# Two-layer forward pass: recurrent mixers, MLP, convolutions, product-key experts, final norm

A Trainium2 kernel in Tile, and a series of changes to it. Each change is traced through the code, then its result is given.

The kernel processes 256 tokens as two chunks of 128 rows, each held in `h[c]`, and carries recurrent states and convolution halos from chunk 0 to chunk 1. Each chunk passes through `stage_in`, `stage_mix`, `stage_mlp`, `stage_conv` and `stage_peer`; weights stream over `nc.sync` into ring tiles, PE accumulates in PSUM, and the vector and scalar engines evacuate and transform. In `stage_peer`, 128 gathered rows per token and table come in by indirect DMA, and the second table is summed half on the vector engine and half through PE into `acc`. Semaphores are derived from the recorded reads and writes of each tile, and a reused slot passes on only after every access to its earlier tile. Priorities choose among ready work and add no dependencies.

## The inputs

The reference program's inputs, by name, type and shape:

~~~text
x: float32 [1, 256, 1024]
p: float32 [1, 1, 256, 256]
pre_mix_norm: float32 [1, 1024]
w_in: float32 [1, 1024, 4104]
gdn_conv: float32 [1, 4, 1536]
gdn_a_log: float32 [1, 4]
gdn_dt_bias: float32 [1, 4]
gdn_norm: float32 [1, 128]
hgrn_lb_logits: float32 [1, 512]
hgrn_norm: float32 [1, 128]
w_out: float32 [1, 1024, 1024]
post_mix_norm: float32 [1, 1024]
pre_mlp_norm: float32 [1, 1024]
w_mlp_up: float32 [1, 1024, 4096]
w_mlp_down: float32 [1, 4096, 1024]
post_mlp_norm: float32 [1, 1024]
w_ple_proj: float32 [1, 256, 1024]
ple_norm: float32 [1, 1024]
w_ple_gate: float32 [1, 1024, 1024]
meta_tokens_2: float32 [16, 1024]
norm_mix_g_2: float32 [1, 1024]
w_in_2: float32 [1, 1024, 2560]
sc_conv_w_2: float32 [1, 3, 512]
cf_conv_w_2: float32 [1, 31, 512]
cf_conv_b_2: float32 [1, 512]
cf_ln_g_2: float32 [1, 512]
cf_ln_b_2: float32 [1, 512]
out_norm_g_sc_2: float32 [1, 512]
out_norm_g_cf_2: float32 [1, 512]
w_out_2: float32 [1, 1024, 1024]
norm_ffn_g_2: float32 [1, 1024]
peer_w_q_2: float32 [1, 1024, 2048]
peer_sub_keys_2: float32 [1, 8, 2, 128, 128]
peer_u_2: float32 [1, 16384, 1024]
peer_v_2: float32 [1, 16384, 1024]
final_norm_g_2: float32 [1024]
~~~

## The kernel

This version passes the check below.

~~~python
from contextlib import ExitStack
import concourse.bass as bass
import concourse.tile as tile
from concourse import mybir
from concourse._compat import with_exitstack
import concourse._compat as _compat
def _warn_once_fixed(msg, *args, **kwargs):
    pass
_compat.warn_once_per_call_stack = _warn_once_fixed
_compat.log.warn_once_per_call_stack = _warn_once_fixed
FT = mybir.dt.float32
BF = mybir.dt.bfloat16
I32 = mybir.dt.int32
U32 = mybir.dt.uint32
AF = mybir.ActivationFunctionType
OP = mybir.AluOpType
AX = mybir.AxisListType
P = 128
T = 256
D = 1024
KT = D // P
EPS = 1e-6
NEG = -3.0e38
N_META = 16
TM = T + N_META
DBG = None
MARK = None
@with_exitstack
def body(ctx: ExitStack, tc: tile.TileContext, A, out):
    nc = tc.nc
    V, S, G, PE = nc.vector, nc.scalar, nc.gpsimd, nc.tensor
    def dbg(name, t, view=lambda o: o):
        if DBG is not None and name in DBG:
            nc.sync.dma_start(view(DBG[name]), t)
    def mark(label):
        if MARK is not None:
            MARK.append((nc.next_id(), label))
    def pool(name, bufs=1, side="left"):
        return tc.tile_pool(name=name, bufs=bufs, side=side, reuse_waits="tile")
    consts = ctx.enter_context(pool("consts"))
    resid = ctx.enter_context(pool("resid"))
    def psum(name, bufs, cx=ctx, side="left"):
        return cx.enter_context(tc.tile_pool(name=name, bufs=bufs, side=side, space=bass.MemoryType.PSUM))
    class Stream:
        def __init__(self, name, pmm, ptp=None, small=None, scratch=None, ring=None, xp=None):
            self.pmm, self.ptp, self.small, self.scratch, self.ring, self.xp = pmm, ptp, small, scratch, ring, xp
            self.name = name
        def mm(self, shape=(P, 512)):
            return self.pmm.tile(list(shape), FT, name="mm" + self.name, tag="mm" if self.pmm is not p0tp else "tp")
        def tp(self):
            if self.ptp is None:
                return self.mm((P, 4, P))
            return self.ptp.tile([P, 4, P], FT, name="tp" + self.name, tag="tp")
    def bc(ap, n):
        return bass.AP(tensor=ap.tensor, offset=ap.offset, ap=[[0, P], [1, n]])
    h = []
    for c in range(2):
        t = resid.tile([P, D], FT, name=f"h{c}")
        with tc.high_priority(offset=(600000, 350000)[c]):
            nc.sync.dma_start(t, A["x"][0, c * P:(c + 1) * P, :])
        h.append(t)
    w2p = ctx.enter_context(pool("w2", 3, "right"))
    w1ctx = ctx.enter_context(ExitStack())
    w1p = w1ctx.enter_context(pool("w1", 3, "right"))
    p0tp, p1mm = psum("p0tp", 1), psum("p1mm", 2)
    mixps = ctx.enter_context(ExitStack())
    pg, ph = psum("pg", 2, mixps), psum("ph", 1, mixps)
    p0ctx = ctx.enter_context(ExitStack())
    p0mm = psum("p0mm", 2, p0ctx, "right")
    def load_w(Z, w, c0, n, kt=KT, k0=0):
        t = Z.ring.tile([P, kt, n], FT, name="w", tag="w")
        nc.sync.dma_start(t, w.rearrange("(k p) n -> p k n", p=P)[:, k0:k0 + kt, c0:c0 + n])
        return t
    mark("const")
    ident = consts.tile([P, P], FT, name="ident")
    upper = consts.tile([P, P], FT, name="upper")
    negm = consts.tile([P, P], FT, name="negm")
    lev = consts.tile([P, 8, P], BF, name="lev")
    ones = consts.tile([P, P], FT, name="ones")
    mhalf = consts.tile([P, 8], FT, name="mhalf")
    cols = [consts.tile([P, P], FT, name=f"cols{i}") for i in range(3)]
    iota16 = consts.tile([P, 16], FT, name="iota16")
    adt = consts.tile([P, 8], FT, name="adt")
    gnorm = consts.tile([P, P], FT, name="gnorm")
    hnorm = consts.tile([P, P], FT, name="hnorm")
    at = {}
    with ExitStack() as st:
        st.enter_context(tc.high_priority(offset=500000))
        tp_ = st.enter_context(pool("init"))
        ji = tp_.tile([P, P], I32, name="ji")
        G.iota(ji, pattern=[[1, P]], base=0, channel_multiplier=-1)
        V.tensor_scalar(ident, ji, 0.0, None, op0=OP.is_equal)
        rowsrc = [[("pre_mix_norm", 8), ("gdn_conv", 48)],
                  [("pre_mlp_norm", 8), ("norm_mix_g_2", 8), ("norm_ffn_g_2", 8), ("sc_conv_w_2", 12), ("cf_conv_b_2", 4),
                   ("cf_ln_g_2", 4), ("cf_ln_b_2", 4), ("out_norm_g_sc_2", 4), ("out_norm_g_cf_2", 4),
                   ("hgrn_lb_logits", 4)],
                  [("cf_conv_w_2", 124)]]
        rows = [tp_.tile([P, P], FT, name=f"rows{i}") for i in range(3)]
        for i, part in enumerate(rowsrc):
            V.memset(rows[i], 0.0)
            r = 0
            for name, n in part:
                a = A[name]
                nc.scalar.dma_start(rows[i][r:r + n, :], bass.AP(tensor=a.tensor, offset=a.offset, ap=[[P, n], [1, P]]))
                at[name] = (i, r)
                r += n
            pt = p0tp.tile([P, 4, P], FT, name="ptc", tag="tp")[:, 0, :]
            PE.transpose(pt, rows[i], ident)
            V.tensor_copy(cols[i], pt)
        nc.scalar.dma_start(adt[:, 0:4], bc(A["gdn_a_log"], 4))
        nc.scalar.dma_start(adt[:, 4:8], bc(A["gdn_dt_bias"], 4))
        nc.scalar.dma_start(gnorm, bc(A["gdn_norm"], P))
        nc.scalar.dma_start(hnorm, bc(A["hgrn_norm"], P))
        V.tensor_scalar(upper, ji, 0.0, None, op0=OP.is_ge)
        V.tensor_scalar(negm, upper, 1.0, 1.0e30, op0=OP.subtract, op1=OP.mult)
        strict = tp_.tile([P, P], FT, name="strict")
        V.tensor_scalar(strict, ji, 0.0, None, op0=OP.is_gt)
        ii = tp_.tile([P, P], I32, name="ii")
        jj = tp_.tile([P, P], I32, name="jj")
        G.iota(ii, pattern=[[1, P]], base=0, channel_multiplier=0)
        G.iota(jj, pattern=[[0, P]], base=0, channel_multiplier=1)
        xj = tp_.tile([P, P], I32, name="xj")
        V.tensor_tensor(xj, ii, jj, op=OP.bitwise_xor)
        xf = tp_.tile([P, P], FT, name="xf")
        V.tensor_tensor(xf, xj, strict, op=OP.mult)
        for l in range(8):
            V.tensor_scalar(lev[:, l, :], xf, float(2 ** l) - 0.5, None, op0=OP.is_ge)
        for l in range(7):
            V.tensor_sub(lev[:, l, :], lev[:, l, :], lev[:, l + 1, :])
        V.memset(ones, 1.0)
        V.memset(mhalf, -0.5)
        G.iota(iota16, pattern=[[1, 16]], base=0, channel_multiplier=0, allow_small_or_imprecise_dtypes=True)
    def col(name, i, n=1):
        b, r0 = at[name]
        return cols[b][:, r0 + i:r0 + i + n]
    pr = ctx.enter_context(pool("peer"))
    carry = ctx.enter_context(pool("carry"))
    st = []
    for c in range(2):
        st.append(Stream(str(c), (p0mm, p1mm)[c], (p0tp, None)[c],
                         small=ctx.enter_context(pool(f"small{c}", 2)),
                         scratch=ctx.enter_context(pool(f"scratch{c}", 2 - c)),
                         ring=(w1p, w2p)[c], xp=ctx.enter_context(pool(f"xT{c}", 2 - c))))
    ain = ctx.enter_context(pool("ain", 2))
    aout1 = ctx.enter_context(pool("aout1"))
    mixctx = ctx.enter_context(ExitStack())
    Zg = Stream("g", pg, small=mixctx.enter_context(pool("smallg", 2)))
    Zh = Stream("h", ph, small=mixctx.enter_context(pool("smallh", 2)))
    mixp, mix2 = mixctx.enter_context(pool("mp")), mixctx.enter_context(pool("m2", 2))
    a0ctx = ctx.enter_context(ExitStack())
    aouts = [a0ctx.enter_context(pool("aout0")), aout1]
    def gain(pl, name, tag, n=D):
        t = pl.tile([P, n], FT, name="gain", tag=tag)
        nc.sync.dma_start(t, bc(A[name], n))
        return t
    def rsqrt_of(Z, ss, n, scale, np_=P):
        t = Z.small.tile([P, n], FT, name="rs", tag=f"rs{n}")
        r_ = Z.small.tile([P, n], FT, name="rr", tag=f"rr{n}")
        with tc.high_priority(offset=300000):
            G.tensor_scalar(t[:np_], ss[:np_], scale, EPS, op0=OP.mult, op1=OP.add)
            G.tensor_tensor(r_[:np_], t[:np_], mhalf[:np_, :n], op=OP.pow)
        return r_
    def row_rstd(Z, x, n=D, np_=P):
        jk = Z.scratch.tile([P, n], FT, name="jk", tag="jk")
        ss = Z.small.tile([P, 1], FT, name="ss", tag="ss")
        S.activation(jk[:np_], x, AF.Square, accum_out=ss[:np_])
        return rsqrt_of(Z, ss, 1, 1.0 / n, np_)
    def transpose_in(Z, dst, x, n, g=None, np_=P, c0=0):
        for k0 in range(0, n, 4):
            m = min(4, n - k0)
            pt = Z.tp()
            for k in range(m):
                PE.transpose(pt[:, k, :np_], x[:np_, (k0 + k) * P:(k0 + k + 1) * P], ident[:np_, :np_])
            d = dst[:, k0:k0 + m, c0:c0 + np_]
            if g is None:
                S.copy(d, pt[:, :m, :np_])
            else:
                V.tensor_tensor(d, pt[:, :m, :np_],
                                g[:, k0:k0 + m][:, :, None].to_broadcast([P, m, np_]), op=OP.mult)
    def norm_T(Z, dst, x, gname, np_=P, c0=0):
        r_ = row_rstd(Z, x[:np_], np_=np_)
        xs = Z.scratch.tile([P, D], FT, name="xs", tag="jk")
        V.tensor_scalar(xs[:np_], x[:np_], r_[:np_], None, op0=OP.mult)
        transpose_in(Z, dst, xs, KT, g=col(gname, 0, 8), np_=np_, c0=c0)
    def nat512(Z, xT, w, c0):
        ps = Z.mm()
        for kh in range(2):
            wt = load_w(Z, w, c0, 512, kt=4, k0=kh * 4)
            for k in range(4):
                PE.matmul(ps, xT[:, kh * 4 + k, :], wt[:, k, :], start=kh + k == 0, stop=kh * 4 + k == 7)
        return ps
    def trans_blocks(Z, xT, w, c0, nb, n, evac):
        for b0 in range(0, nb, 2):
            wt = load_w(Z, w, c0 + b0 * P, 2 * P)
            for b in range(2):
                ps = Z.mm()
                for k in range(KT):
                    PE.matmul(ps[:, :n], wt[:, k, b * P:(b + 1) * P], xT[:, k, :n], start=k == 0, stop=k == KT - 1)
                evac(b0 + b, ps[:, :n])
    def post_norm_add(Z, y, c, gt):
        r_ = row_rstd(Z, y)
        V.scalar_tensor_tensor(y, y, r_, gt, op0=OP.mult, op1=OP.mult)
        V.tensor_add(h[c], h[c], y)
    def head4(ap):
        return ap[:, :, None].to_broadcast([P, 4, P])
    def over4(ap):
        return ap[:, None, :].to_broadcast([P, 4, P])
    S1 = carry.tile([P, 4, P], FT, name="S1")
    S1h = carry.tile([P, 4, P], FT, name="S1h")
    halo = carry.tile([P, 12, 3], FT, name="halo")
    uhalo = carry.tile([P, 4, 30], FT, name="uhalo")
    xhalo = carry.tile([P, 4, 2], FT, name="xhalo")
    ea = carry.tile([P, 4], FT, name="ea")
    lb = carry.tile([P, 4], FT, name="lb")
    olb = carry.tile([P, 4], FT, name="olb")
    def stage_in(c):
        mark("stage_in%d" % c)
        o = {}
        Z = st[c]
        if True:
            m2, aout = ain, aouts[c]
            xT = Z.xp.tile([P, KT, P], FT, name="xT", tag="xT")
            norm_T(Z, xT, h[c], "pre_mix_norm")
            w_in = A["w_in"][0]
            cv = aout.tile([P, 3, 4, P], FT, name="cv")
            cur = {}
            def conv(blk, ps):
                q = m2.tile([P, P + 3], FT, name="qkvT")
                if c == 0:
                    V.memset(q[:, 0:3], 0.0)
                else:
                    V.tensor_copy(q[:, 0:3], halo[:, blk, :])
                S.copy(q[:, 3:], ps)
                if c == 0:
                    V.tensor_copy(halo[:, blk, :], q[:, P:])
                y = cv[:, blk // 4, blk % 4, :]
                V.tensor_scalar(y, q[:, 0:P], col("gdn_conv", blk), None, op0=OP.mult)
                for k in range(1, 4):
                    V.scalar_tensor_tensor(y, q[:, k:k + P], col("gdn_conv", k * 12 + blk), y,
                                           op0=OP.mult, op1=OP.add)
                if blk % 4 == 3:
                    S.activation(cv[:, blk // 4], cv[:, blk // 4], AF.Silu)
            trans_blocks(Z, xT, w_in, 0, 12, P, conv)
            o["cv"] = cv
            z = aout.tile([P, 512], FT, name="z")
            ab = aout.tile([P, 8], FT, name="ab")
            for i in (1, 0):
                wt = load_w(Z, w_in, 1536 + 260 * i, 260)
                ps = Z.mm()
                for k in range(KT):
                    PE.matmul(ps[:, :260], xT[:, k, :], wt[:, k, :], start=k == 0, stop=k == KT - 1)
                if i == 0:
                    S.activation(z[:, :260], ps[:, :260], AF.Silu)
                else:
                    V.tensor_copy(ab, ps[:, 252:260])
                    S.activation(z[:, 260:], ps[:, :252], AF.Silu)
            fT = aout.tile([P, 4, P], FT, name="fT")
            trans_blocks(Z, xT, w_in, 2056, 4, P, lambda b, ps: V.tensor_copy(fT[:, b, :], ps))
            qT = aout.tile([P, 4, P], FT, name="qT")
            trans_blocks(Z, xT, w_in, 3080, 4, P, lambda b, ps: S.activation(qT[:, b, :], ps, AF.Silu))
            iN = aout.tile([P, 512], FT, name="iN")
            V.tensor_copy(iN, nat512(Z, xT, w_in, 2568))
            gN = aout.tile([P, 512], FT, name="gN")
            S.activation(gN, nat512(Z, xT, w_in, 3592), AF.Silu)
            o.update(z=z, ab=ab, fT=fT, qT=qT, iN=iN, gN=gN)
        return o
    def gdn(c, a, mp, m2):
        mark("gdn%d" % c)
        cv = a["cv"]
        Z = Zg
        if c == 0:
            S.activation(ea, adt[:, 0:4], AF.Exp)
        beta = mp.tile([P, 4], FT, name="beta")
        S.activation(beta, a["ab"][:, 4:8], AF.Sigmoid)
        t = mp.tile([P, 4], FT, name="sp0")
        V.tensor_add(t, a["ab"][:, 0:4], adt[:, 4:8])
        u = mp.tile([P, 4], FT, name="sp1")
        S.activation(u, t, AF.Abs)
        S.activation(u, u, AF.Exp, scale=-1.0)
        S.activation(u, u, AF.Ln, bias=1.0)
        V.scalar_tensor_tensor(u, t, 0.0, u, op0=OP.max, op1=OP.add)
        gdec = mp.tile([P, 4], FT, name="gdec")
        V.scalar_tensor_tensor(gdec, u, -1.0, ea, op0=OP.mult, op1=OP.mult)
        nat = []
        for s in range(3):
            pt = Z.tp()
            for b in range(4):
                PE.transpose(pt[:, b, :], cv[:, s, b, :], ident)
            if s < 2:
                xn = mp.tile([P, 4, P], FT, name=f"nat{s}", tag=f"nat{s}")
                S.copy(xn, pt)
                sq = m2.tile([P, 4, P], FT, name="sq", tag="t4")
                V.tensor_mul(sq, xn, xn)
                ss = Z.small.tile([P, 4], FT, name="ss4")
                V.tensor_reduce(ss, sq, axis=AX.X, op=OP.add)
                rr = rsqrt_of(Z, ss, 4, 1.0)
                if s == 0:
                    V.tensor_scalar(rr, rr, float(P) ** -0.5, None, op0=OP.mult)
                V.tensor_tensor(xn, xn, head4(rr), op=OP.mult)
            else:
                xn = mp.tile([P, 4, P], FT, name="vb")
                V.tensor_tensor(xn, pt, head4(beta), op=OP.mult)
            nat.append(xn)
        qn, kn, vb = nat
        qkT = []
        for s in range(2):
            pt = Z.tp()
            for b in range(4):
                PE.transpose(pt[:, b, :], nat[s][:, b, :], ident)
            xt_ = mp.tile([P, 4, P], FT, name=f"qk{s}T")
            S.copy(xt_, pt)
            qkT.append(xt_)
        qnT, knT = qkT
        gcR = Z.mm((P, 4, P))
        for b in range(4):
            PE.matmul(gcR[:, b, :], gdec[:, b:b + 1].to_broadcast([P, P]), upper, start=True, stop=True)
        bR = Z.mm((P, 4, P))
        for b in range(4):
            PE.matmul(bR[:, b, :], beta[:, b:b + 1].to_broadcast([P, P]), ident, start=True, stop=True)
        gs = mp.tile([P, 4, P], FT, name="gs")
        S.copy(gs, gcR)
        kbT = m2.tile([P, 4, P], FT, name="kbT", tag="t4")
        V.tensor_tensor(kbT, bR, knT, op=OP.mult)
        gd = m2.tile([P, 4, P], FT, name="gd", tag="t4")
        V.tensor_tensor(gd, gs, over4(ident), op=OP.mult)
        gc = mp.tile([P, 4], FT, name="gc")
        V.tensor_reduce(gc, gd, axis=AX.X, op=OP.add)
        dt = mp.tile([P, 4, P], FT, name="dt")
        for b in range(4):
            V.scalar_tensor_tensor(dt[:, b, :], gs[:, b, :], gc[:, b:b + 1], negm, op0=OP.subtract, op1=OP.min)
        S.activation(dt, dt, AF.Exp)
        kb = Z.mm((P, 4, P))
        for b in range(4):
            PE.matmul(kb[:, b, :], knT[:, b, :], kbT[:, b, :], start=True, stop=True)
        NT = mp.tile([P, 4, P], FT, name="NT")
        V.tensor_tensor(NT, kb, dt, op=OP.mult)
        qk = Z.mm((P, 4, P))
        for b in range(4):
            PE.matmul(qk[:, b, :], knT[:, b, :], qnT[:, b, :], start=True, stop=True)
        qkd = mp.tile([P, 4, P], FT, name="qkd")
        V.tensor_tensor(qkd, qk, dt, op=OP.mult)
        X = m2.tile([P, 4, P], FT, name="X", tag="X")
        nm = m2.tile([P, 4, P], FT, name="nm", tag="nm")
        V.tensor_tensor(nm, NT, over4(lev[:, 0, :]), op=OP.mult)
        V.tensor_tensor(X, over4(ident), nm, op=OP.subtract)
        pt = Z.tp()
        for b in range(4):
            PE.transpose(pt[:, b, :], X[:, b, :], ident)
        Tm = m2.tile([P, 4, P], FT, name="Tm", tag="Tm")
        S.copy(Tm, pt)
        for l in range(1, 7):
            nm = m2.tile([P, 4, P], FT, name="nm", tag="nm")
            V.tensor_tensor(nm, NT, over4(lev[:, l, :]), op=OP.mult)
            py = Z.mm((P, 4, P))
            for b in range(4):
                PE.matmul(py[:, b, :], nm[:, b, :], Tm[:, b, :], start=True, stop=True)
            y = mp.tile([P, 4, P], FT, name="y", tag="y")
            S.copy(y, py)
            pz = Z.mm((P, 4, P))
            for b in range(4):
                PE.matmul(pz[:, b, :], y[:, b, :], X[:, b, :], start=True, stop=True)
            X2 = m2.tile([P, 4, P], FT, name="X", tag="X")
            V.tensor_tensor(X2, X, pz, op=OP.subtract)
            if l < 6:
                pz2 = Z.mm((P, 4, P))
                for b in range(4):
                    PE.matmul(pz2[:, b, :], X[:, b, :], y[:, b, :], start=True, stop=True)
                T2 = m2.tile([P, 4, P], FT, name="Tm", tag="Tm")
                V.tensor_tensor(T2, Tm, pz2, op=OP.subtract)
                Tm = T2
            X = X2
        o = mp.tile([P, 4, P], FT, name="oa", tag="nat0")
        vn = mp.tile([P, 4, P], FT, name="vn", tag="y")
        if c == 0:
            pu = Z.mm((P, 4, P))
            for b in range(4):
                PE.matmul(pu[:, b, :], X[:, b, :], vb[:, b, :], start=True, stop=True)
            S.copy(vn, pu)
            po = Z.mm((P, 4, P))
            for b in range(4):
                PE.matmul(po[:, b, :], qkd[:, b, :], vn[:, b, :], start=True, stop=True)
            V.tensor_copy(o, po)
            kt = mp.tile([P, 4], FT, name="kt")
            V.tensor_tensor(kt, gs[:, :, P - 1], gc, op=OP.subtract)
            S.activation(kt, kt, AF.Exp)
            V.tensor_tensor(kn, kn, head4(kt), op=OP.mult)
            p1 = Z.mm((P, 4, P))
            for b in range(4):
                PE.matmul(p1[:, b, :], kn[:, b, :], vn[:, b, :], start=True, stop=True)
            S.copy(S1, p1)
        else:
            eg = mp.tile([P, 4], FT, name="eg")
            S.activation(eg, gc, AF.Exp)
            V.tensor_mul(eg, eg, beta)
            V.tensor_tensor(kn, kn, head4(eg), op=OP.mult)
            pw = Z.mm((P, 4, P))
            for b in range(4):
                PE.matmul(pw[:, b, :], kn[:, b, :], X[:, b, :], start=True, stop=True)
            wT = m2.tile([P, 4, P], FT, name="wT", tag="Tm")
            V.tensor_scalar(wT, pw, -1.0, None, op0=OP.mult)
            pu = Z.mm((P, 4, P))
            for b in range(4):
                PE.matmul(pu[:, b, :], X[:, b, :], vb[:, b, :], start=True, stop=False)
                PE.matmul(pu[:, b, :], wT[:, b, :], S1[:, b, :], start=False, stop=True)
            S.copy(vn, pu)
            S.activation(gs, gs, AF.Exp)
            qg = m2.tile([P, 4, P], FT, name="qg", tag="t4")
            V.tensor_tensor(qg, qnT, gs, op=OP.mult)
            po = Z.mm((P, 4, P))
            for b in range(4):
                PE.matmul(po[:, b, :], qg[:, b, :], S1[:, b, :], start=True, stop=False)
                PE.matmul(po[:, b, :], qkd[:, b, :], vn[:, b, :], start=False, stop=True)
            V.tensor_copy(o, po)
        return o
    def hgrn(c, a, mp, m2):
        mark("hgrn%d" % c)
        Z = Zh
        fT, qT, iN = a["fT"], a["qT"], a["iN"]
        if c == 0:
            lgt = col("hgrn_lb_logits", 0, 4)
            V.tensor_sub(lb, lgt, lgt)
            S.activation(lb, lb, AF.Exp)
            lr = mp.tile([P, 4], FT, name="lr")
            V.reciprocal(lr, lb)
            V.tensor_mul(lb, lb, lr)
            V.tensor_sub(lb, lb, lb)
            V.tensor_scalar(olb, lb, -1.0, 1.0, op0=OP.mult, op1=OP.add)
        kT = mp.tile([P, 4, P], FT, name="kT")
        S.activation(kT, fT, AF.Sigmoid, scale=-1.0)
        V.tensor_tensor(kT, kT, head4(olb), op=OP.mult)
        ca = mp.tile([P, 4, P], FT, name="ca")
        cc = mp.tile([P, 4, P], FT, name="cc", tag="cc")
        X_ = mp.tile([P, 4, P], FT, name="Xh")
        Q_ = mp.tile([P, 4, P], FT, name="Qh")
        S.activation(X_, fT, AF.Abs)
        S.activation(X_, X_, AF.Exp, scale=-1.0)
        S.activation(X_, X_, AF.Ln, bias=1.0)
        V.scalar_tensor_tensor(ca, fT, 0.0, X_, op0=OP.min, op1=OP.subtract)
        K_ = fT
        V.tensor_scalar(K_, fT, -1.0, 80.0, op0=OP.mult, op1=OP.min)
        S.activation(K_, K_, AF.Exp)
        V.tensor_tensor(K_, K_, head4(lb), op=OP.mult)
        S.activation(X_, K_, AF.Ln, bias=1.0)
        V.tensor_add(ca, ca, X_)
        V.memset(cc, 0.0)
        att = mp.tile([P, 4, P], FT, name="att")
        pa = Z.mm((P, 4, P))
        for b in range(4):
            PE.matmul(pa[:, b, :], kT[:, b, :], qT[:, b, :], start=True, stop=True)
        V.tensor_tensor(att, pa, over4(ident), op=OP.mult)
        for l in range(7):
            s = 1 << l
            def halves(t):
                v_ = t.rearrange("p h (n two s) -> p (h n) two s", two=2, s=s)
                return v_[:, :, 0, :], v_[:, :, 1, :]
            aL, aR = halves(ca)
            cL, cR = halves(cc)
            xL, xR = halves(X_)
            S.activation(xL, cL, AF.Exp)
            S.activation(xR, aR, AF.Exp)
            V.tensor_mul(Q_, qT, X_)
            V.tensor_mul(K_, kT, X_)
            pa = Z.mm((P, 4, P))
            for b in range(4):
                PE.matmul(pa[:, b, :], K_[:, b, :], Q_[:, b, :], start=True, stop=True)
            V.copy_predicated(att, over4(lev[:, l, :]).bitcast(mybir.dt.uint16), pa)
            n = 4 * P // (2 * s)
            V.tensor_tensor(cL, cL, aR[:, :, s - 1:s].to_broadcast([P, n, s]), op=OP.add)
            V.tensor_tensor(aR, aR, aL[:, :, s - 1:s].to_broadcast([P, n, s]), op=OP.add)
        o = mp.tile([P, 4, P], FT, name="ob", tag="cc")
        if c == 0:
            S.activation(X_, cc, AF.Exp)
            V.tensor_mul(K_, kT, X_)
            pt = Z.tp()
            for b in range(4):
                PE.transpose(pt[:, b, :], K_[:, b, :], ident)
            ksn = mp.tile([P, 4, P], FT, name="ksn", tag="Xh")
            S.copy(ksn, pt)
            p1 = Z.mm((P, 4, P))
            for b in range(4):
                PE.matmul(p1[:, b, :], ksn[:, b, :], iN[:, b * P:(b + 1) * P], start=True, stop=True)
            S.copy(S1h, p1)
        else:
            S.activation(X_, ca, AF.Exp)
            V.tensor_mul(Q_, qT, X_)
        po = Z.mm((P, 4, P))
        for b in range(4):
            PE.matmul(po[:, b, :], att[:, b, :], iN[:, b * P:(b + 1) * P], start=True, stop=c == 0)
            if c == 1:
                PE.matmul(po[:, b, :], Q_[:, b, :], S1h[:, b, :], start=False, stop=True)
        V.tensor_copy(o, po)
        return o
    def stage_mix(c, a):
        rows_ = slice(c * P, (c + 1) * P)
        mixT = st[c].xp.tile([P, KT, P], FT, name="mixT", tag="xT")
        for i in range(2):
            o = (gdn, hgrn)[i](c, a, mixp, mix2)
            mark("gn%d.%d" % (c, i))
            Z, gt, wn = ((Zg, a["z"], gnorm), (Zh, a["gN"], hnorm))[i]
            dbg(("oa_raw", "ob_raw")[i], o, lambda o: o[rows_].rearrange("p (h d) -> p h d", h=4))
            sq = mix2.tile([P, 4, P], FT, name="sq", tag=("t4", "t4h")[i], bufs=2 - i)
            V.tensor_mul(sq, o, o)
            ss = Z.small.tile([P, 4], FT, name="ss4")
            V.tensor_reduce(ss, sq, axis=AX.X, op=OP.add)
            rr = rsqrt_of(Z, ss, 4, 1.0 / P)
            V.tensor_tensor(o, o, head4(rr), op=OP.mult)
            V.tensor_tensor(o, o, over4(wn), op=OP.mult)
            V.tensor_tensor(o, o, gt.rearrange("p (h d) -> p h d", h=4), op=OP.mult)
            dbg("mix", o, lambda q: q[rows_, i * 512:(i + 1) * 512].rearrange("p (h d) -> p h d", h=4))
            transpose_in(Z, mixT[:, i * 4:(i + 1) * 4, :], o.rearrange("p h d -> p (h d)"), 4)
        return mixT
    def stage_mlp(c, mixT):
        mark("stage_mlp%d" % c)
        Z = st[c]
        rows_ = slice(c * P, (c + 1) * P)
        with ExitStack() as mx:
            mp = mx.enter_context(pool("mlp"))
            m2 = mx.enter_context(pool("mlp2", 2))
            m1 = mp
            gt = gain(m1, "post_mix_norm", "gb")
            y = mp.tile([P, D], FT, name="y", tag="y")
            for n in range(2):
                S.copy(y[:, n * 512:(n + 1) * 512], nat512(Z, mixT, A["w_out"][0], n * 512))
            post_norm_add(Z, y, c, gt)
            dbg("h1", h[c], lambda o: o[rows_])
            xT = Z.xp.tile([P, KT, P], FT, name="xT", tag="xT")
            norm_T(Z, xT, h[c], "pre_mlp_norm")
            uT = mp.tile([P, 32, P], FT, name="uT")
            def relu2(b, ps):
                r_ = m2.tile([P, P], FT, name="relu")
                S.activation(r_, ps, AF.Relu)
                V.tensor_mul(uT[:, b, :], r_, r_)
            mark("up%d" % c)
            trans_blocks(Z, xT, A["w_mlp_up"][0], 0, 32, P, relu2)
            acc = [Z.mm() for i in range(2)]
            mark("down%d" % c)
            for kc in range(16):
                wt = load_w(Z, A["w_mlp_down"][0], 0, D, kt=2, k0=kc * 2)
                for k in range(2):
                    kk = kc * 2 + k
                    for n in range(2):
                        PE.matmul(acc[n], uT[:, kk, :], wt[:, k, n * 512:(n + 1) * 512], start=kk == 0, stop=kk == 31)
            y = mp.tile([P, D], FT, name="y", tag="y")
            for n in range(2):
                S.copy(y[:, n * 512:(n + 1) * 512], acc[n])
            gt = gain(m1, "post_mlp_norm", "gb")
            post_norm_add(Z, y, c, gt)
            dbg("h2", h[c], lambda o: o[rows_])
            mark("ple%d" % c)
            gt = gain(m1, "ple_norm", "gb")
            pn = mp.tile([P, 2 * P], FT, name="pn")
            nc.sync.dma_start(pn, A["p"][0, 0, rows_, :])
            pT = mp.tile([P, 2, P], FT, name="pT")
            transpose_in(Z, pT, pn, 2)
            wt = load_w(Z, A["w_ple_proj"][0], 0, D, kt=2)
            e = mp.tile([P, D], FT, name="e", tag="y")
            for n in range(2):
                ps = Z.mm()
                for k in range(2):
                    PE.matmul(ps, pT[:, k, :], wt[:, k, n * 512:(n + 1) * 512], start=k == 0, stop=k == 1)
                S.copy(e[:, n * 512:(n + 1) * 512], ps)
            r_ = row_rstd(Z, e)
            V.scalar_tensor_tensor(e, e, r_, gt, op0=OP.mult, op1=OP.mult)
            xT = Z.xp.tile([P, KT, P], FT, name="xT", tag="xT")
            transpose_in(Z, xT, h[c], KT)
            for n in range(2):
                ns = slice(n * 512, (n + 1) * 512)
                sg = m1.tile([P, 512], FT, name="sg")
                S.activation(sg, nat512(Z, xT, A["w_ple_gate"][0], n * 512), AF.Sigmoid)
                V.tensor_mul(sg, sg, e[:, ns])
                V.tensor_add(h[c][:, ns], h[c][:, ns], sg)
            dbg("h3", h[c], lambda o: o[rows_])
    def stage_conv(c):
        mark("stage_conv%d" % c)
        Z = st[c]
        rows_ = slice(c * P, (c + 1) * P)
        M = N_META if c == 0 else 0
        W = P + M
        with ExitStack() as mx:
            mp = mx.enter_context(pool("cv"))
            m2 = mx.enter_context(pool("cv2", 2))
            x2 = mp.tile([P, KT, W], FT, name="x2")
            if c == 0:
                mt = mp.tile([P, D], FT, name="mt")
                nc.sync.dma_start(mt[:N_META], A["meta_tokens_2"])
                norm_T(Z, x2, mt, "norm_mix_g_2", np_=N_META, c0=0)
            norm_T(Z, x2, h[c], "norm_mix_g_2", c0=M)
            w2 = A["w_in_2"][0]
            uc = mp.tile([P, 4, 30 + P], FT, name="uc")
            if c == 0:
                V.memset(uc[:, :, :14], 0.0)
            else:
                V.tensor_copy(uc[:, :, :30], uhalo)
            sg = mp.tile([P, 4, W], FT, name="sgg")
            trans_blocks(Z, x2, w2, 2048, 4, W, lambda b, ps: S.activation(sg[:, b, :], ps, AF.Sigmoid))
            cf = mp.tile([P, 4, P], FT, name="cf")
            def conv31(E, b):
                E.tensor_scalar(cf[:, b, :], uc[:, b, 0:P], col("cf_conv_w_2", b), col("cf_conv_b_2", b),
                                op0=OP.mult, op1=OP.add)
                for k in range(1, 31):
                    E.scalar_tensor_tensor(cf[:, b, :], uc[:, b, k:k + P], col("cf_conv_w_2", k * 4 + b), cf[:, b, :],
                                           op0=OP.mult, op1=OP.add)
            trans_blocks(Z, x2, w2, 1536, 4, W,
                         lambda b, ps: V.tensor_tensor(uc[:, b, 30 - M:], ps, sg[:, b, :], op=OP.mult))
            for b in range(4):
                conv31(G if b in C31[c] else V, b)
            xv = mp.tile([P, 4, 2 + P], FT, name="xv")
            xm = mp.tile([P, 4, W], FT, name="xm")
            trans_blocks(Z, x2, w2, 0, 4, W, lambda b, ps: S.copy(xm[:, b, :], ps))
            def cxv(b, ps):
                if c == 0:
                    V.tensor_tensor(xv[:, b, :], ps[:, M - 2:], xm[:, b, M - 2:], op=OP.mult)
                else:
                    V.tensor_tensor(xv[:, b, 2:], ps, xm[:, b, :], op=OP.mult)
            if c == 1:
                V.tensor_copy(xv[:, :, 0:2], xhalo)
            trans_blocks(Z, x2, w2, 1024, 4, W, cxv)
            if c == 0:
                V.tensor_copy(uhalo, uc[:, :, P:])
                V.tensor_copy(xhalo, xv[:, :, P:])
            sc = mp.tile([P, 4, P], FT, name="sc")
            def conv3(b, ps):
                V.tensor_scalar(sc[:, b, :], xv[:, b, 0:P], col("sc_conv_w_2", b), None, op0=OP.mult)
                for k in range(1, 3):
                    V.scalar_tensor_tensor(sc[:, b, :], xv[:, b, k:k + P], col("sc_conv_w_2", k * 4 + b),
                                           sc[:, b, :], op0=OP.mult, op1=OP.add)
                V.tensor_tensor(sc[:, b, :], ps, sc[:, b, :], op=OP.mult)
            trans_blocks(Z, x2[:, :, M:], w2, 512, 4, P, conv3)
            def part_sum(src, scale, bias):
                ps = Z.mm()
                for b in range(4):
                    PE.matmul(ps[:, :P], ones, src[:, b, :], start=b == 0, stop=b == 3)
                o = m2.tile([P, P], FT, name="psm_")
                V.tensor_scalar(o, ps[:, :P], scale, bias, op0=OP.mult, op1=OP.add)
                return o
            def part_rstd(src):
                sq = mp.tile([P, 4, P], FT, name="sqc")
                V.tensor_mul(sq, src, src)
                ms = part_sum(sq, 1.0 / 512, EPS)
                S.activation(ms, ms, AF.Sqrt)
                o = m2.tile([P, P], FT, name="rstdc")
                V.reciprocal(o, ms)
                return o
            mark("cvend%d" % c)
            y2 = Z.xp.tile([P, KT, P], FT, name="y2", tag="xT")
            mu = part_sum(cf, 1.0 / 512, 0.0)
            V.tensor_tensor(cf, cf, over4(mu), op=OP.subtract)
            rs = part_rstd(cf)
            V.tensor_tensor(cf, cf, over4(rs), op=OP.mult)
            for b in range(4):
                S.activation(cf[:, b, :], cf[:, b, :], AF.Silu, scale=col("cf_ln_g_2", b), bias=col("cf_ln_b_2", b))
            for i, (src, gn) in enumerate(((sc, "out_norm_g_sc_2"), (cf, "out_norm_g_cf_2"))):
                rs = part_rstd(src)
                V.tensor_tensor(src, src, over4(rs), op=OP.mult)
                V.tensor_tensor(y2[:, i * 4:(i + 1) * 4, :], src, head4(col(gn, 0, 4)), op=OP.mult)
            for n in range(2):
                ns = slice(n * 512, (n + 1) * 512)
                V.tensor_tensor(h[c][:, ns], nat512(Z, y2, A["w_out_2"][0], n * 512), h[c][:, ns], op=OP.add)
            dbg("h4", h[c], lambda o: o[rows_])
    hn = [pr.tile([P, D], FT, name=f"hn{c}") for c in range(2)]
    idx = [pr.tile([P, P], I32, name=f"idx{c}") for c in range(2)]
    gates = [pr.tile([P, 8, 16], FT, name=f"gates{c}") for c in range(2)]
    act = [pr.tile([P, P], FT, name=f"act{c}") for c in range(2)]
    skT = []
    def keys(Z, mp):
        t = mp.tile([P, 16, P], FT, name="skT")
        src = A["peer_sub_keys_2"][0].rearrange("h s n d -> n (h s) d")
        for i in range(2):
            sk = Z.scratch.tile([P, 8, P], FT, name="sk", tag="jk")
            nc.sync.dma_start(sk, src[:, i * 8:(i + 1) * 8, :])
            for g in range(2):
                pt = Z.tp()
                for k in range(4):
                    PE.transpose(pt[:, k, :], sk[:, g * 4 + k, :], ident)
                S.copy(t[:, i * 8 + g * 4:i * 8 + (g + 1) * 4, :], pt)
        return t
    key_t = []
    def stage_hn(c, mp):
        mark("stage_hn%d" % c)
        rows_ = slice(c * P, (c + 1) * P)
        if True:
            Z = st[c]
            nc.sync.dma_start(hn[c], bc(A["norm_ffn_g_2"], D))
            if not key_t:
                key_t.append(keys(Z, mp))
            skT = key_t[0]
            r_ = row_rstd(Z, h[c])
            V.scalar_tensor_tensor(hn[c], h[c], r_, hn[c], op0=OP.mult, op1=OP.mult)
            xT = Z.xp.tile([P, KT, P], FT, name="xT", tag="xT")
            transpose_in(Z, xT, hn[c], KT)
            dbg("hn4", hn[c], lambda o: o[rows_])
        return xT, skT
    def route(c, hd, xT, skT, m2):
        mark("route%d.%d" % (c, hd))
        Z = st[c]
        if True:
            if True:
                qh = m2.tile([P, 2, P], FT, name="qh")
                trans_blocks(Z, xT, A["peer_w_q_2"][0], hd * 256, 2, P, lambda b, ps: S.copy(qh[:, b, :], ps))
                ps = Z.mm()
                sc = m2.tile([P, 2, P], FT, name="scores")
                for s in range(2):
                    PE.matmul(ps[:, s * P:(s + 1) * P], qh[:, s, :], skT[:, hd * 2 + s, :], start=True, stop=True)
                S.copy(sc, ps[:, :2 * P].rearrange("p (s n) -> p s n", s=2))
                v16 = m2.tile([P, 2, 16], FT, name="v16")
                i16 = m2.tile([P, 2, 16], U32, name="i16")
                def top16(v_, i_, x_):
                    V.max(v_[:, 0:8], x_)
                    V.max_index(i_[:, 0:8], v_[:, 0:8], x_)
                    V.match_replace(x_, v_[:, 0:8], x_, NEG)
                    V.max(v_[:, 8:16], x_)
                    V.max_index(i_[:, 8:16], v_[:, 8:16], x_)
                for s in range(2):
                    top16(v16[:, s, :], i16[:, s, :], sc[:, s, :])
                cand = m2.tile([P, 16, 16], FT, name="cand")
                V.tensor_tensor(cand, v16[:, 0, :][:, :, None].to_broadcast([P, 16, 16]),
                                v16[:, 1, :][:, None, :].to_broadcast([P, 16, 16]), op=OP.add)
                vals = m2.tile([P, 16], FT, name="vals")
                pos = m2.tile([P, 16], U32, name="pos")
                top16(vals, pos, cand.rearrange("p a b -> p (a b)"))
                gt_ = gates[c][:, hd, :]
                V.tensor_scalar(gt_, vals, vals[:, 0:1], None, op0=OP.subtract)
                sm = m2.tile([P, 1], FT, name="sm")
                S.activation(gt_, gt_, AF.Exp, accum_out=sm)
                V.reciprocal(sm, sm)
                V.tensor_scalar(gt_, gt_, sm, None, op0=OP.mult)
                sel = []
                for s in range(2):
                    pi = m2.tile([P, 16], U32, name="pi")
                    if s == 0:
                        V.tensor_single_scalar(pi, pos, 4, op=OP.logical_shift_right)
                    else:
                        V.tensor_single_scalar(pi, pos, 15, op=OP.bitwise_and)
                    pf = m2.tile([P, 16], FT, name="pf")
                    V.tensor_copy(pf, pi)
                    ef = m2.tile([P, 16], FT, name="ef")
                    V.tensor_copy(ef, i16[:, s, :])
                    eq = m2.tile([P, 16, 16], FT, name="eq")
                    V.tensor_tensor(eq, pf[:, :, None].to_broadcast([P, 16, 16]),
                                    iota16[:, None, :].to_broadcast([P, 16, 16]), op=OP.is_equal)
                    V.tensor_tensor(eq, eq, ef[:, None, :].to_broadcast([P, 16, 16]), op=OP.mult)
                    es = m2.tile([P, 16], FT, name=f"es{s}")
                    V.tensor_reduce(es, eq, axis=AX.X, op=OP.add)
                    sel.append(es)
                V.scalar_tensor_tensor(idx[c][:, hd * 16:(hd + 1) * 16], sel[0], 128.0, sel[1],
                                       op0=OP.mult, op1=OP.add)
    def experts(c, hd, acc, gb, wk):
        mark("exp%d.%d" % (c, hd))
        hs = slice(hd * 16, hd * 16 + 16)
        for s in range(hd * 16, hd * 16 + 16):
            rw = gb.tile([P, D], FT, name="rw")
            G.indirect_dma_start(out=rw, out_offset=None, in_=A["peer_u_2"][0],
                                 in_offset=bass.IndirectOffsetOnAxis(ap=idx[c][:, s:s + 1], axis=0))
            V.tensor_tensor_reduce(rw, rw, hn[c], 1.0, 0.0, OP.mult, OP.add, accum_out=act[c][:, s:s + 1])
        wg = wk.tile([P, 16], FT, name="wg", bufs=2)
        S.activation(wg, act[c][:, hs], AF.Gelu_apprx_tanh)
        V.tensor_mul(wg, wg, gates[c][:, hd, :])
        for k in range(16):
            s = hd * 16 + k
            rw = gb.tile([P, D], FT, name="rw")
            G.indirect_dma_start(out=rw, out_offset=None, in_=A["peer_v_2"][0],
                                 in_offset=bass.IndirectOffsetOnAxis(ap=idx[c][:, s:s + 1], axis=0))
            if VDVE(c, hd, k):
                V.scalar_tensor_tensor(h[c], rw, wg[:, k:k + 1], h[c], op0=OP.mult, op1=OP.add)
            else:
                dg = wk.tile([P, P], FT, name="dg", bufs=3)
                S.activation(dg, ident, AF.Copy, scale=wg[:, k:k + 1])
                first = all(VDVE(c, *divmod(j, 16)) for j in range(s))
                last = all(VDVE(c, *divmod(j, 16)) for j in range(s + 1, P))
                with tc.high_priority(offset=PRI["vpe"]):
                    for n in range(2):
                        PE.matmul(acc[:, n * 512:(n + 1) * 512], dg, rw[:, n * 512:(n + 1) * 512], start=first, stop=last)
    def stage_peer(c, mp, m2, gb, wk):
        rows_ = slice(c * P, (c + 1) * P)
        with tc.high_priority(offset=PRI["hn"][c]):
            xT, skT = stage_hn(c, mp)
        acc = pva.tile([P, D], FT, name="vacc")
        for hd in range(8):
            with tc.high_priority(offset=PRI["route"][c][hd]):
                route(c, hd, xT, skT, m2)
            with tc.high_priority(offset=PRI["exp"][c][hd]):
                experts(c, hd, acc, gb, wk)
        dbg("idx", idx[c], lambda o: o[rows_])
        dbg("gates", gates[c], lambda o: o[rows_].rearrange("p (h k) -> p h k", h=8))
        for n in range(2):
            ns = slice(n * 512, (n + 1) * 512)
            V.tensor_tensor(h[c][:, ns], acc[:, ns], h[c][:, ns], op=OP.add)
        dbg("h5", h[c], lambda o: o[rows_])
        nc.sync.dma_start(hn[c], bc(A["final_norm_g_2"], D))
        r_ = row_rstd(st[c], h[c])
        V.scalar_tensor_tensor(h[c], h[c], r_, hn[c], op0=OP.mult, op1=OP.mult)
        nc.sync.dma_start(out[0, rows_, :], h[c])
    with tc.high_priority(offset=PRI["a0"]):
        a0 = stage_in(0)
        mixT0 = stage_mix(0, a0)
    a0ctx.close()
    with tc.high_priority(offset=PRI["a1"]):
        a1 = stage_in(1)
    with tc.high_priority(offset=PRI["mix1"]):
        mixT1 = stage_mix(1, a1)
    with tc.high_priority(offset=PRI["mlp0"]):
        stage_mlp(0, mixT0)
        stage_conv(0)
    w1ctx.close()
    p0ctx.close()
    st[0].pmm = p0tp
    rt = ctx.enter_context(pool("rt", 1, "right"))
    rt2 = ctx.enter_context(pool("rt2", 2, "right"))
    st[0].ring = rt2
    gb = ctx.enter_context(pool("gb", 6, "right"))
    wk = ctx.enter_context(pool("wk", 1, "right"))
    pva = psum("pva", 1, ctx, "right")
    if True:
        stage_peer(0, rt, rt2, gb, wk)
    mixctx.close()
    mixps.close()
    st[1].ptp = psum("p1tp", 2)
    with tc.high_priority(offset=PRI["mlp1"]):
        stage_mlp(1, mixT1)
        stage_conv(1)
    stage_peer(1, rt, rt2, gb, wk)
C31 = ((), ())
PRI = dict(a0=400000, a1=0, mix1=200000, mlp0=300000, mlp1=200000, vpe=0,
           hn=(300000, 100000),
           route=([300000] * 4 + [100000] * 4, [0] * 8),
           exp=([300000] * 4 + [100000] * 4, [0] * 8))
def VDVE(c, hd, k):
    return k % 2 == 1
_INS = ["x", "p", "pre_mix_norm", "w_in", "gdn_conv", "gdn_a_log", "gdn_dt_bias", "gdn_norm", "hgrn_lb_logits",
        "hgrn_norm", "w_out", "post_mix_norm", "pre_mlp_norm", "w_mlp_up", "w_mlp_down", "post_mlp_norm",
        "w_ple_proj", "ple_norm", "w_ple_gate", "meta_tokens_2", "norm_mix_g_2", "w_in_2", "sc_conv_w_2",
        "cf_conv_w_2", "cf_conv_b_2", "cf_ln_g_2", "cf_ln_b_2", "out_norm_g_sc_2", "out_norm_g_cf_2", "w_out_2",
        "norm_ffn_g_2", "peer_w_q_2", "peer_sub_keys_2", "peer_u_2", "peer_v_2", "final_norm_g_2"]
def kernel(**inputs):
    import numpy as np
    import concourse.bacc as bacc
    from concourse.bass_utils import run_bass_kernel_spmd
    nc = bacc.Bacc("TRN2", target_bir_lowering=False, num_devices=1)
    arrays, args = {}, {}
    for name in _INS:
        a = np.ascontiguousarray(inputs[name])
        arrays[f"in_{name}_dram"] = a
        args[name] = nc.dram_tensor(f"in_{name}_dram", a.shape, mybir.dt.from_np(a.dtype), kind="ExternalInput").ap()
    out = nc.dram_tensor("out_0_dram", (1, T, D), FT, kind="ExternalOutput").ap()
    with tile.TileContext(nc) as tc:
        body(tc, args, out)
    r = run_bass_kernel_spmd(nc, [arrays], core_ids=[0])
    return r.results[0]["out_0_dram"]
~~~

## The check

Each version is built for the chip and then run in the instruction-level simulator with its race detector on. The run must end, and the outputs must be finite and agree with the reference within bounds. A version can fail by a data race (a PSUM bank conflict among them), a semaphore race, a deadlock, NaN or inf, wrong values, a read of memory that it has not written, or a refusal by the build. The simulator fills memory that was never written with NaN and refuses most reads of bytes that still belong to an earlier tile. Tile gives a tile its slot at its first write; tiles of one tag take their slots in the order in which the code first writes them, while other ready work may be reordered; a deadlock over slots is found when the kernel is built.

## Change 1, to the kernel above

~~~diff
--- before.py
+++ after.py
@@ -56,8 +56,7 @@
     h = []
     for c in range(2):
         t = resid.tile([P, D], FT, name=f"h{c}")
-        with tc.high_priority(offset=(600000, 350000)[c]):
-            nc.sync.dma_start(t, A["x"][0, c * P:(c + 1) * P, :])
+        nc.sync.dma_start(t, A["x"][0, c * P:(c + 1) * P, :])
         h.append(t)
     w2p = ctx.enter_context(pool("w2", 3, "right"))
     w1ctx = ctx.enter_context(ExitStack())
~~~

The change drops the `tc.high_priority` wrapper from the two loads of `x` into `h[0]` and `h[1]`, leaving the DMAs at default priority. Two things are to be checked: whether every reader of `h[c]` in `norm_T` and `post_norm_add` still waits for its load, and whether no ring load waiting for a `w` slot on `nc.sync` can stand ahead of the `h` load that slot's release needs.

Each `h{c}` is the only tile of its tag in `resid`, and its first access is `nc.sync.dma_start(t, A["x"][0, c * P:(c + 1) * P, :])`. Its first readers come later in the code: `S.activation(jk[:np_], x, AF.Square, accum_out=ss[:np_])` and the `xs` scaling under `norm_T`, then `V.tensor_add(h[c], h[c], y)` in `post_norm_add`. The recorded write, not the priority, makes them wait. The Trainium skill's "DMA: Bandwidth & Descriptors" states that only the full count of 16 means all data has landed, and that full count is what a reader waits for.

`w1p` and `w2p` have 3 slots each. With raised priority, three `w` loads of `stage_in(0)` may stand on `nc.sync` before the `h[0]` load, but free slots let them run. The fourth receives a slot only after the first tile's matmuls are in the schedule. Those read `xT`, which is made from `h[0]`, so the `h[0]` load already stands earlier on the queue. Stream 1 has the same chain through `w2p` and `h[1]`. The `h` loads need no reused slot and no earlier writer, so no circle can contain them.

Verdict: it passes the check.

Result: the version passed the check.

## Change 2, to the kernel above

~~~diff
--- before.py
+++ after.py
@@ -594,16 +594,14 @@
             sg = mp.tile([P, 4, W], FT, name="sgg")
             trans_blocks(Z, x2, w2, 2048, 4, W, lambda b, ps: S.activation(sg[:, b, :], ps, AF.Sigmoid))
             cf = mp.tile([P, 4, P], FT, name="cf")
-            def conv31(E, b):
-                E.tensor_scalar(cf[:, b, :], uc[:, b, 0:P], col("cf_conv_w_2", b), col("cf_conv_b_2", b),
+            def conv31(b, ps):
+                V.tensor_tensor(uc[:, b, 30 - M:], ps, sg[:, b, :], op=OP.mult)
+                V.tensor_scalar(cf[:, b, :], uc[:, b, 0:P], col("cf_conv_w_2", b), col("cf_conv_b_2", b),
                                 op0=OP.mult, op1=OP.add)
                 for k in range(1, 31):
-                    E.scalar_tensor_tensor(cf[:, b, :], uc[:, b, k:k + P], col("cf_conv_w_2", k * 4 + b), cf[:, b, :],
+                    V.scalar_tensor_tensor(cf[:, b, :], uc[:, b, k:k + P], col("cf_conv_w_2", k * 4 + b), cf[:, b, :],
                                            op0=OP.mult, op1=OP.add)
-            trans_blocks(Z, x2, w2, 1536, 4, W,
-                         lambda b, ps: V.tensor_tensor(uc[:, b, 30 - M:], ps, sg[:, b, :], op=OP.mult))
-            for b in range(4):
-                conv31(G if b in C31[c] else V, b)
+            trans_blocks(Z, x2, w2, 1536, 4, W, conv31)
             xv = mp.tile([P, 4, 2 + P], FT, name="xv")
             xm = mp.tile([P, 4, W], FT, name="xm")
             trans_blocks(Z, x2, w2, 0, 4, W, lambda b, ps: S.copy(xm[:, b, :], ps))
~~~

The change merges the 31-tap convolution into the `trans_blocks` callback, so each block's gated write of `uc` is followed at once by its taps on `V`, and `C31` is no longer read. Two things are to be checked: whether block `b`'s taps read only columns of `uc[:, b, :]` already written, halo included, and whether each `ps` slot is released without needing a later block.

For `c == 0`, `M` is 16 and `W` is 144: the memset fills `uc` columns 0 to 13, and the callback's `V.tensor_tensor` writes 144 columns from `30 - M` = 14, ending at 157. For `c == 1`, `uhalo` fills columns 0 to 29 and the callback writes 30 to 157. Tap `k` reads `uc[:, b, k:k + P]`, so tap 30 ends at column 157. Each block's taps read only its own `b`, whose 158 columns are all written by earlier instructions. The Trainium skill's "VectorE: DVE Perf Modes" says program order alone does not make such a same-engine read safe; the recorded overlap on `uc` supplies the wait.

`ps` has one reader, the first instruction of `conv31`; the 31 tap instructions touch only `uc`, `cols` and `cf`. Its `mm` slot, one of 2, is therefore free before the taps finish. Each `w` tile serves two blocks and is released by their 16 matmuls, which need no tap. Nothing in block `b` waits on block `b + 1`. `C31` was `((), ())`, so the taps were on `V` already and compute the same sums.

Verdict: it passes the check.

Result: the version passed the check.

## Change 3, on top of change 2

~~~diff
--- before.py
+++ after.py
@@ -56,8 +56,7 @@
     h = []
     for c in range(2):
         t = resid.tile([P, D], FT, name=f"h{c}")
-        with tc.high_priority(offset=(600000, 350000)[c]):
-            nc.sync.dma_start(t, A["x"][0, c * P:(c + 1) * P, :])
+        nc.sync.dma_start(t, A["x"][0, c * P:(c + 1) * P, :])
         h.append(t)
     w2p = ctx.enter_context(pool("w2", 3, "right"))
     w1ctx = ctx.enter_context(ExitStack())
@@ -75,10 +74,10 @@
     ident = consts.tile([P, P], FT, name="ident")
     upper = consts.tile([P, P], FT, name="upper")
     negm = consts.tile([P, P], FT, name="negm")
-    lev = consts.tile([P, 8, P], BF, name="lev")
+    lev = consts.tile([P, 8, P], FT, name="lev")
     ones = consts.tile([P, P], FT, name="ones")
     mhalf = consts.tile([P, 8], FT, name="mhalf")
-    cols = [consts.tile([P, P], FT, name=f"cols{i}") for i in range(3)]
+    cols = [consts.tile([P, P], FT, name=f"cols{i}") for i in range(2)]
     iota16 = consts.tile([P, 16], FT, name="iota16")
     adt = consts.tile([P, 8], FT, name="adt")
     gnorm = consts.tile([P, P], FT, name="gnorm")
@@ -90,27 +89,29 @@
         ji = tp_.tile([P, P], I32, name="ji")
         G.iota(ji, pattern=[[1, P]], base=0, channel_multiplier=-1)
         V.tensor_scalar(ident, ji, 0.0, None, op0=OP.is_equal)
-        rowsrc = [[("pre_mix_norm", 8), ("gdn_conv", 48)],
-                  [("pre_mlp_norm", 8), ("norm_mix_g_2", 8), ("norm_ffn_g_2", 8), ("sc_conv_w_2", 12), ("cf_conv_b_2", 4),
-                   ("cf_ln_g_2", 4), ("cf_ln_b_2", 4), ("out_norm_g_sc_2", 4), ("out_norm_g_cf_2", 4),
-                   ("hgrn_lb_logits", 4)],
-                  [("cf_conv_w_2", 124)]]
-        rows = [tp_.tile([P, P], FT, name=f"rows{i}") for i in range(3)]
-        for i, part in enumerate(rowsrc):
-            V.memset(rows[i], 0.0)
-            r = 0
-            for name, n in part:
-                a = A[name]
-                nc.scalar.dma_start(rows[i][r:r + n, :], bass.AP(tensor=a.tensor, offset=a.offset, ap=[[P, n], [1, P]]))
-                at[name] = (i, r)
-                r += n
-            pt = p0tp.tile([P, 4, P], FT, name="ptc", tag="tp")[:, 0, :]
-            PE.transpose(pt, rows[i], ident)
-            V.tensor_copy(cols[i], pt)
+        rowsrc = [("pre_mix_norm", 8), ("pre_mlp_norm", 8), ("norm_mix_g_2", 8), ("norm_ffn_g_2", 8),
+                  ("gdn_conv", 48), ("sc_conv_w_2", 12), ("cf_conv_b_2", 4), ("cf_ln_g_2", 4), ("cf_ln_b_2", 4),
+                  ("out_norm_g_sc_2", 4), ("out_norm_g_cf_2", 4), ("hgrn_lb_logits", 4)]
+        rows = [tp_.tile([P, P], FT, name=f"rows{i}") for i in range(2)]
+        V.memset(rows[0], 0.0)
+        V.memset(rows[1], 0.0)
+        r = 0
+        for name, n in rowsrc:
+            a = A[name]
+            nc.scalar.dma_start(rows[0][r:r + n, :], bass.AP(tensor=a.tensor, offset=a.offset, ap=[[P, n], [1, P]]))
+            at[name] = (0, r)
+            r += n
+        a = A["cf_conv_w_2"]
+        nc.scalar.dma_start(rows[1][:124, :], bass.AP(tensor=a.tensor, offset=a.offset, ap=[[P, 124], [1, P]]))
+        at["cf_conv_w_2"] = (1, 0)
         nc.scalar.dma_start(adt[:, 0:4], bc(A["gdn_a_log"], 4))
         nc.scalar.dma_start(adt[:, 4:8], bc(A["gdn_dt_bias"], 4))
         nc.scalar.dma_start(gnorm, bc(A["gdn_norm"], P))
         nc.scalar.dma_start(hnorm, bc(A["hgrn_norm"], P))
+        for i in range(2):
+            pt = p0tp.tile([P, 4, P], FT, name="ptc", tag="tp")[:, 0, :]
+            PE.transpose(pt, rows[i], ident)
+            V.tensor_copy(cols[i], pt)
         V.tensor_scalar(upper, ji, 0.0, None, op0=OP.is_ge)
         V.tensor_scalar(negm, upper, 1.0, 1.0e30, op0=OP.subtract, op1=OP.mult)
         strict = tp_.tile([P, P], FT, name="strict")
@@ -463,7 +464,7 @@
             pa = Z.mm((P, 4, P))
             for b in range(4):
                 PE.matmul(pa[:, b, :], K_[:, b, :], Q_[:, b, :], start=True, stop=True)
-            V.copy_predicated(att, over4(lev[:, l, :]).bitcast(mybir.dt.uint16), pa)
+            V.copy_predicated(att, over4(lev[:, l, :]).bitcast(U32), pa)
             n = 4 * P // (2 * s)
             V.tensor_tensor(cL, cL, aR[:, :, s - 1:s].to_broadcast([P, n, s]), op=OP.add)
             V.tensor_tensor(aR, aR, aL[:, :, s - 1:s].to_broadcast([P, n, s]), op=OP.add)
@@ -758,13 +759,13 @@
             rw = gb.tile([P, D], FT, name="rw")
             G.indirect_dma_start(out=rw, out_offset=None, in_=A["peer_v_2"][0],
                                  in_offset=bass.IndirectOffsetOnAxis(ap=idx[c][:, s:s + 1], axis=0))
-            if VDVE(c, hd, k):
+            if VDVE(c, k):
                 V.scalar_tensor_tensor(h[c], rw, wg[:, k:k + 1], h[c], op0=OP.mult, op1=OP.add)
             else:
                 dg = wk.tile([P, P], FT, name="dg", bufs=3)
                 S.activation(dg, ident, AF.Copy, scale=wg[:, k:k + 1])
-                first = all(VDVE(c, *divmod(j, 16)) for j in range(s))
-                last = all(VDVE(c, *divmod(j, 16)) for j in range(s + 1, P))
+                first = hd == 0 and not any(not VDVE(c, j) for j in range(k))
+                last = hd == 7 and not any(not VDVE(c, j) for j in range(k + 1, 16))
                 with tc.high_priority(offset=PRI["vpe"]):
                     for n in range(2):
                         PE.matmul(acc[:, n * 512:(n + 1) * 512], dg, rw[:, n * 512:(n + 1) * 512], start=first, stop=last)
@@ -817,12 +818,11 @@
         stage_mlp(1, mixT1)
         stage_conv(1)
     stage_peer(1, rt, rt2, gb, wk)
-C31 = ((), ())
 PRI = dict(a0=400000, a1=0, mix1=200000, mlp0=300000, mlp1=200000, vpe=0,
            hn=(300000, 100000),
            route=([300000] * 4 + [100000] * 4, [0] * 8),
            exp=([300000] * 4 + [100000] * 4, [0] * 8))
-def VDVE(c, hd, k):
+def VDVE(c, k):
     return k % 2 == 1
 _INS = ["x", "p", "pre_mix_norm", "w_in", "gdn_conv", "gdn_a_log", "gdn_dt_bias", "gdn_norm", "hgrn_lb_logits",
         "hgrn_norm", "w_out", "post_mix_norm", "pre_mlp_norm", "w_mlp_up", "w_mlp_down", "post_mlp_norm",
~~~

The change stores `lev` in fp32, packs the parameter rows into two tables, removes the `x` load priorities, and rewrites `VDVE` with its `first` and `last` flags. Two things are to be checked: whether `lev` bitcast to `U32` gives `copy_predicated` the same mask, and whether `first` and `last` mark exactly the first and last matmul into `acc`.

`lev[:, l, :]` is a difference of two `is_ge` results with rising thresholds, so it holds only 1.0 or +0.0. In fp32 these are 0x3F800000 and 0, and a 4-byte to 4-byte bitcast keeps the `[P, 4, P]` shape. `copy_predicated` therefore sees nonzero words at exactly the old positions, and `gdn` multiplies by the same 0 and 1.

`VDVE(c, k)` leaves even `k` to PE: 8 matmuls per head and half, 64 for each half. `first` holds only at head 0, `k` = 0, and `last` only at head 7, `k` = 14. Each half of `acc` is 512 fp32 values, one bank, so the two `start` matmuls clear separate banks and all others accumulate.

The packed rows count 116 and 124, within 128, and `at` points to tables 0 and 1. Space decides the rest: `lev` grows 2,048 B and `cols` shrinks 512 B. By the printed shapes, the pools open before `wk` take 126,944 B on the left and 83,776 B on the right. With 1,664 B for `wk` that is 212,384 B, within the 208 KiB named in the Trainium skill's "SBUF — State Buffer".

Verdict: it passes the check.

Result: the version passed the check.

## Change 4, on top of change 3

~~~diff
--- before.py
+++ after.py
@@ -288,7 +288,7 @@
             for b in range(4):
                 PE.transpose(pt[:, b, :], cv[:, s, b, :], ident)
             if s < 2:
-                xn = mp.tile([P, 4, P], FT, name=f"nat{s}", tag=f"nat{s}")
+                xn = mp.tile([P, 4, P], FT, name=f"nat{s}")
                 S.copy(xn, pt)
                 sq = m2.tile([P, 4, P], FT, name="sq", tag="t4")
                 V.tensor_mul(sq, xn, xn)
@@ -370,7 +370,7 @@
                 V.tensor_tensor(T2, Tm, pz2, op=OP.subtract)
                 Tm = T2
             X = X2
-        o = mp.tile([P, 4, P], FT, name="oa", tag="nat0")
+        o = mp.tile([P, 4, P], FT, name="oa")
         vn = mp.tile([P, 4, P], FT, name="vn", tag="y")
         if c == 0:
             pu = Z.mm((P, 4, P))
@@ -414,7 +414,6 @@
             V.tensor_copy(o, po)
         return o
     def hgrn(c, a, mp, m2):
-        mark("hgrn%d" % c)
         Z = Zh
         fT, qT, iN = a["fT"], a["qT"], a["iN"]
         if c == 0:
@@ -430,7 +429,7 @@
         S.activation(kT, fT, AF.Sigmoid, scale=-1.0)
         V.tensor_tensor(kT, kT, head4(olb), op=OP.mult)
         ca = mp.tile([P, 4, P], FT, name="ca")
-        cc = mp.tile([P, 4, P], FT, name="cc", tag="cc")
+        cc = mp.tile([P, 4, P], FT, name="cc")
         X_ = mp.tile([P, 4, P], FT, name="Xh")
         Q_ = mp.tile([P, 4, P], FT, name="Qh")
         S.activation(X_, fT, AF.Abs)
@@ -566,13 +565,12 @@
             transpose_in(Z, xT, h[c], KT)
             for n in range(2):
                 ns = slice(n * 512, (n + 1) * 512)
-                sg = m1.tile([P, 512], FT, name="sg")
+                sg = m2.tile([P, 512], FT, name="sg")
                 S.activation(sg, nat512(Z, xT, A["w_ple_gate"][0], n * 512), AF.Sigmoid)
                 V.tensor_mul(sg, sg, e[:, ns])
                 V.tensor_add(h[c][:, ns], h[c][:, ns], sg)
             dbg("h3", h[c], lambda o: o[rows_])
     def stage_conv(c):
-        mark("stage_conv%d" % c)
         Z = st[c]
         rows_ = slice(c * P, (c + 1) * P)
         M = N_META if c == 0 else 0
@@ -640,7 +638,6 @@
                 o = m2.tile([P, P], FT, name="rstdc")
                 V.reciprocal(o, ms)
                 return o
-            mark("cvend%d" % c)
             y2 = Z.xp.tile([P, KT, P], FT, name="y2", tag="xT")
             mu = part_sum(cf, 1.0 / 512, 0.0)
             V.tensor_tensor(cf, cf, over4(mu), op=OP.subtract)
@@ -675,22 +672,21 @@
         return t
     key_t = []
     def stage_hn(c, mp):
-        mark("stage_hn%d" % c)
         rows_ = slice(c * P, (c + 1) * P)
         if True:
             Z = st[c]
-            nc.sync.dma_start(hn[c], bc(A["norm_ffn_g_2"], D))
+            Z.ring = w2p
+            gt = gain(Z.scratch, "norm_ffn_g_2", "jk")
             if not key_t:
                 key_t.append(keys(Z, mp))
             skT = key_t[0]
             r_ = row_rstd(Z, h[c])
-            V.scalar_tensor_tensor(hn[c], h[c], r_, hn[c], op0=OP.mult, op1=OP.mult)
+            V.scalar_tensor_tensor(hn[c], h[c], r_, gt, op0=OP.mult, op1=OP.mult)
             xT = Z.xp.tile([P, KT, P], FT, name="xT", tag="xT")
             transpose_in(Z, xT, hn[c], KT)
             dbg("hn4", hn[c], lambda o: o[rows_])
         return xT, skT
     def route(c, hd, xT, skT, m2):
-        mark("route%d.%d" % (c, hd))
         Z = st[c]
         if True:
             if True:
~~~

The change drops several tile tags and `mark` calls, moves `sg` to `m2`, sets `Z.ring` to `w2p` in `stage_hn`, and loads the norm gain into a `jk` tile of `Z.scratch`. Two things are to be checked: whether each stream's `jk` slots can hold `gt` while `row_rstd` writes its own tile, and whether `w2p` can serve both streams' `w` tiles in code order.

`pool(f"scratch{c}", 2 - c)` gives stream 0 two `jk` slots and stream 1 one. `gain(Z.scratch, "norm_ffn_g_2", "jk")` fills one by DMA, and its last reader is `V.scalar_tensor_tensor(hn[c], h[c], r_, gt, op0=OP.mult, op1=OP.mult)`. For `c == 0` the other slot serves the two `sk` tiles of `keys` and then the tile of `row_rstd`, each released in turn.

For `c == 1`, `gt` takes the only slot. `S.activation(jk[:np_], x, AF.Square, accum_out=ss[:np_])` must write the next `jk` tile, so it waits for `gt` to be released. That release needs the `scalar_tensor_tensor`, which needs `r_`; `r_` comes from `ss`, and `ss` is written by the waiting activation. One slot, two tiles needed together: the circle is closed.

`w2p` has three slots and now serves stream 0's routing before `stage_mlp(1)`. Those eight loads depend on nothing in `stage_mlp(1)`, so sharing makes no circle. In `stage_peer(1)`, heads 0 to 2 fill the three slots, but their matmuls need `xT` from the blocked `hn[1]`; head 3's load waits as a consequence. The build stops with a deadlock over `jk`.

Verdict: it deadlocks.

Result: the version deadlocked.

~~~text
DeadlockException: Deadlock detected!
Tile jk_6398 (needed by I-6400, InstActivation from kernel.py::167) is waiting for a slot of tag 'jk' (without tag= or offset=, a tile's tag is its name) of pool 'scratch1' (bufs=1); all of that tag's slots are held by gain_6396.
Tile w_7213 (needed by I-7214, InstDMACopy from kernel.py::71) is waiting for a slot of tag 'w' (without tag= or offset=, a tile's tag is its name) of pool 'w2' (bufs=3); all of that tag's slots are held by w_6421, w_6685, w_6949.
If the tiles on a line above must be live at the same time, raise bufs= for their tag or give some of them another tag.
  line 839, in kernel: with tile.TileContext(nc) as tc:
~~~
